# A change to a kernel

A Trainium2 kernel in raw Bass. Each change is traced through the code before it is run; then its result is given, and at the end why.

## The inputs

From the reference program:

~~~python
D_MODEL = 1024
BATCH = 1
SEQ = 512
DEPTH = 1
N_META = 16
EPS = 1e-6
ROPE_THETA = 10000.0
GLA_HEADS = 4
GLA_DK = 64
GLA_DV = 128
GLA_LOWRANK = 16
GLA_GATE_NORM = 16.0
GLA_CHUNK = 64
DSA_HEADS = 8
DSA_HD = 64
IDX_HEADS = 8
IDX_HD = 64
TOPK_MAX = 256
Q_BLOCK = 128
D_FF = 2816
GLA_WIDTH = GLA_HEADS * GLA_DV
DSA_WIDTH = DSA_HEADS * DSA_HD
MIX_WIDTH = GLA_WIDTH + DSA_WIDTH
IN_SIZES = (GLA_HEADS * GLA_DK, GLA_HEADS * GLA_DK, GLA_WIDTH, GLA_WIDTH, GLA_LOWRANK,
            DSA_WIDTH, DSA_WIDTH, DSA_WIDTH, IDX_HEADS * IDX_HD, IDX_HD, IDX_HEADS)
IN_COLS = sum(IN_SIZES)
kernel_name = "hymba_gla_dsa_macaron"
_drawn_inputs = setup_inputs
def setup_inputs(seed: int = 0) -> dict:
    key = jax.random.key(seed)
    ks = jax.random.split(key, 20)
    f32 = jnp.float32
    def w(k, shape, fan_in):
        return jax.random.normal(k, shape, f32) * (fan_in ** -0.5)
    def gain(k, shape):
        return 1.0 + 0.02 * jax.random.normal(k, shape, f32)
    return {
        "x": jax.random.normal(ks[0], (BATCH, SEQ, D_MODEL), f32),
        "meta_tokens": jax.random.normal(ks[1], (N_META, D_MODEL), f32),
        "ffn1_norm": gain(ks[2], (DEPTH, D_MODEL)),
        "ffn1_w_gate": w(ks[3], (DEPTH, D_MODEL, D_FF), D_MODEL),
        "ffn1_w_up": w(ks[4], (DEPTH, D_MODEL, D_FF), D_MODEL),
        "ffn1_w_down": w(ks[5], (DEPTH, D_FF, D_MODEL), D_FF),
        "mix_norm": gain(ks[6], (DEPTH, D_MODEL)),
        "w_in": w(ks[7], (DEPTH, D_MODEL, IN_COLS), D_MODEL),
        "gla_w_a2": w(ks[8], (DEPTH, GLA_LOWRANK, GLA_HEADS * GLA_DK), GLA_LOWRANK),
        "gla_b_a": 0.01 * jax.random.normal(ks[9], (DEPTH, GLA_HEADS * GLA_DK), f32),
        "gla_head_norm": gain(ks[10], (DEPTH, GLA_DV)),
        "w_out": w(ks[11], (DEPTH, MIX_WIDTH, D_MODEL), MIX_WIDTH),
        "ffn2_norm": gain(ks[12], (DEPTH, D_MODEL)),
        "ffn2_w_gate": w(ks[13], (DEPTH, D_MODEL, D_FF), D_MODEL),
        "ffn2_w_up": w(ks[14], (DEPTH, D_MODEL, D_FF), D_MODEL),
        "ffn2_w_down": w(ks[15], (DEPTH, D_FF, D_MODEL), D_FF),
        "final_norm": gain(ks[16], (D_MODEL,)),
    }
def setup_inputs(seed=0):
    import zlib
    import numpy as np
    out = dict(_drawn_inputs(seed))
    spreads = {}
    factors = {'ffn1_norm': 4.279,
     'mix_norm': 2.689,
     'gla_b_a': 8.0,
     'gla_head_norm': 6.431,
     'ffn2_norm': 7.825,
     'final_norm': 2.857}
    for name, (base, spread) in spreads.items():
        noise = np.random.default_rng([zlib.crc32(name.encode()), seed]).standard_normal(out[name].shape)
        drawn = base * np.exp(spread * noise) if base else spread * noise
        out[name] = __import__('jax').numpy.asarray(drawn.astype(out[name].dtype))
    for name, factor in factors.items():
        out[name] = (out[name] * factor).astype(out[name].dtype)
    return out
~~~

## The kernel

This version passes the check below. Parts that the changes do not touch are left out, as marked.

~~~python
import math
from contextlib import ExitStack
import concourse.bass as bass
from concourse import mybir
F32 = mybir.dt.float32
F32R = mybir.dt.float32r
U8 = mybir.dt.uint8
ALU = mybir.AluOpType
ACT = mybir.ActivationFunctionType
AX_X = mybir.AxisListType.X
P = 128
D = 1024
KT = D // P
META, SEQ = 16, 512
TOK = META + SEQ
HALF = TOK // 2
# ... lines 17 to 19 left out
GLA_HEADS, DK, DV = 4, 64, 128
HD = 64
HEADS = 8
TOPK = min(256, SEQ // 4)
# ... lines 24 to 29 left out
GROUPS = [(0, 8), (8, 8), (16, FT - 16)]
FFN_UNITS = 2 * FT + KT * len(GROUPS)
C_GQK, C_GV, C_GR, C_GA, C_DQK, C_DV, C_IQ, C_IK = 0, 512, 1024, 1536, 1552, 2576, 3088, 3600
N_GA, N_IKW, G_COL = 16, HD + HEADS, 96
M_IQ, M_IKW, M_GV, M_DQK, M_DV, M_GQK, M_GR, MIX_UNITS = 0, 4, 5, 9, 17, 21, 25, 29
N_DQK = 8
U_FFN1 = 0
U_MIX = U_FFN1 + FFN_UNITS
# ... lines 38 to 40 left out
BLK = [(0, TOPK)] + [(TOPK + 100 * i, 100) for i in range((TOK - TOPK) // 100)]
SEEN = [s + n for s, n in BLK]
MASK_AT = [sum(SEEN[:b]) for b in range(len(BLK))]
WIN = [(w, min(P, TOK - w)) for w in range(0, TOK, P)]
# ... lines 45 to 48 left out
RC_BLK = [4, 5, 6, 7, 8]
OUT_HALVES = [(4, 2), (4, 3), (4, 0), (4, 1), (0, 0), (0, 1), (0, 2), (0, 3)]
# ... lines 51 to 62 left out
def build(nc, x, meta, ffn1, ffn2, mix_norm, w_in, w_a2, b_a, head_norm, w_out, final_norm,
          cos_t, sin_t, out):
    ctx = ExitStack()
    with ctx:
        def sb(name, shape, dt=F32, scope=ctx):
            return scope.enter_context(nc.sbuf_tensor(name, shape, dt))
        def sem(name):
            return ctx.enter_context(nc.semaphore(name))
        ps = ctx.enter_context(nc.psum_tensor("ps", [P, 8, 512], F32))
# ... lines 72 to 81 left out
        ident = sb("ident", [P, P])
# ... lines 83 to 88 left out
        scrap = sb("scrap", [P, 1])
        n_orow = len(WIN) * GLA_HEADS
        pick = sb("pick", [P, 2 * n_orow - 1])
        ffn_scope = ExitStack()
        ah = sb("ah", [P, KT, TOK], F32R, ffn_scope)
        al = sb("al", [P, KT, TOK], F32R, ffn_scope)
        xin = sb("xin", [P, 5, D], F32, ffn_scope)
        ffn_scope.close()
        pja = sb("pja", [P, 8, TOK])
# ... lines 98 to 104 stand in the diff
        ikga = sb("ikga", [P, 2, TOK])
        ik, ga = ikga[:, 0, :], ikga[:, 1, :]
        gb = sb("gb", [P, 2, TOK])
        tri = sb("tri", [P, P])
        lvm = sb("lvm", [P, len(LEVELS), P], U8)
        S = t1[:, 0:GLA_HEADS * DV].rearrange("p (g n) -> p g n", g=GLA_HEADS)
        small = sb("small", [P, 112])
        rcol = small[:, 0:10]
        iwt = small[:, 16:48]
        orow = t0[0:len(WIN) * GLA_HEADS, 0:P]
        rout = small[:, 76:80]
        top8 = [small[:, 96:104], small[:, 104:112]]
        elast = small[:, 56:66]
        wa2 = sb("wa2", [N_GA, 2, P])
        iqs, iq_lo = ah, al[:, 0:4, :]
        index_scope = ExitStack()
        iks = sb("iks", [P, 2, TOK], F32R, index_scope)
        index_scope.close()
        gla_scope = ExitStack()
        xa = sb("xa", [P, 2, TOK], F32, gla_scope)
        xb = sb("xb", [P, 2, TOK], F32, gla_scope)
        gv = sb("gv", [P, 5, 512], F32, gla_scope)
        gla_scope.close()
# ... lines 128 to 137 stand in the diff
        oT = dv[:, :, :].rearrange("p c n -> p (c n)")[:, 0:4 * TOK].rearrange("p (a n) -> p a n", a=4)
        nba = small[:, 48:50]
        def at_win(w):
            width = WIN[w][1]
# ... lines 142 to 165 left out
        tok_turned, tok_kept, v_kept = sem("tok_turned"), sem("tok_kept"), sem("v_kept")
# ... lines 167 to 169 left out
        z_done, gate_neg, gate_abs, gate_exp, gate_ln, gate_g, gate_cum = (
            sem("z_done"), sem("gate_neg"), sem("gate_abs"), sem("gate_exp"), sem("gate_ln"), sem("gate_g"),
            sem("gate_cum"))
        zq_zero, picked = sem("zq_zero"), sem("picked")
        gqk_scaled, lv_diff, lv_exp, lv_x, lv_mm, at_done = (
            sem("gqk_scaled"), sem("lv_diff"), sem("lv_exp"), sem("lv_x"), sem("lv_mm"), sem("at_done"))
        kd_turned, kd_kept, s_mm, s_new, o_mm = (
            sem("kd_turned"), sem("kd_kept"), sem("s_mm"), sem("s_new"), sem("o_mm"))
        o_sq, o_sum, o_var, o_inv, o_rstd, gr_kept, gr_silu, o_spread, m_hi, m_lo = (
            sem("o_sq"), sem("o_sum"), sem("o_var"), sem("o_inv"), sem("o_rstd"), sem("gr_kept"),
# ... lines 180 to 187 stand in the diff
        g_hi, g_lo = sem("g_hi"), sem("g_lo")
        o_gated, o_normed, tri_done, nba_done = sem("o_gated"), sem("o_normed"), sem("tri_done"), sem("nba_done")
        at_act, h_early, out_even, sq2_done = sem("at_act"), sem("h_early"), sem("out_even"), sem("sq2_done")
# ... lines 191 to 203 left out
        def keep_x(eng, n):
            c, w = x_cols(n)
            eng.wait_ge(x_turned, n + 1)
            src = ps[:, n % 8, 0:4 * w].rearrange("p (k n) -> p k n", k=4)
            dst = h[:, 4 * (n % 2):4 * (n % 2) + 4, c:c + w]
            if n % 2 == 1:
                eng.activation(dst, src, ACT.Copy).then_inc(x_kept_act, 1)
            else:
                eng.tensor_copy(dst, src).then_inc(x_kept, 1)
        x_kept_act, sq0_done = sem("x_kept_act"), sem("sq0_done")
        def keep_y(eng, half):
            eng.wait_ge(rstd_done, 4)
            for t in range(4):
                eng.wait_ge(y_turned, 4 * half + t + 1)
                src, dst = ps[:, 4 * half + t, :], xin[:, t, 512 * half:512 * half + 512]
                if half:
                    eng.activation(dst, src, ACT.Copy, scale=rout[:, t:t + 1]).then_inc(y_kept_act, 1)
                else:
                    eng.tensor_scalar(dst, src, rout[:, t:t + 1], None, ALU.mult).then_inc(y_kept, 1)
# ... lines 223 to 254 left out
        def pe_mixer(pe, product, product_k, norm_product):
            for m in range(5):
# ... lines 257 to 260 left out
                rows = G_COL + N_GA if m == M_IKW else P
# ... lines 262 to 280 left out
            def out_mm(n, k, dd, c):
                k0, pair = OUT_HALVES[n]
# ... lines 283 to 338 left out
            for n, (b, hd) in enumerate(INDEX):
                q = index_pair(n)
                if n == 0:
                    pe.wait_ge(v_kept, 1)
# ... lines 343 to 347 left out
                else:
                    if n == 3:
                        pe.wait_ge(v_kept, 2)
                    pe.wait_ge(relu_done, n - 2)
                s, w = BLK[b]
                for a, (k0, kn) in enumerate(key_parts(b)):
                    kn = max(kn, 256)
# ... lines 355 to 376 left out
            for q in range(4):
                v_unit(M_DV, q, BLK)
            def fill_step(n):
                m, k = divmod(n, KT)
                u = U_MIX + FILL_UNITS[m]
                if k == 0:
                    pe.wait_ge(w_split, u + RING + 1)
                    if m == 0:
                        pe.wait_ge(v_kept, 4)
                    else:
                        fill_kept(pe, m - 1)
# ... lines 388 to 400 stand in the diff
                if t >= 2:
                    turn_free(pe, t - 2)
                for c in range(b + 1):
                    sc, wc = BLK[c]
# ... lines 405 to 429 stand in the diff
                    pe.wait_ge(w_split, u + RING + 1)
                for k in range(k0, k1):
                    mm = product_k(u % RING, 6, P, xh, xl, k, KT, k, 1)
                if k1 == KT:
                    mm.then_inc(w_used, 1)
            pe.wait_ge(q_roped, 8)
            pe.wait_ge(pj_kept, 5 + N_DQK)
# ... lines 437 to 461 stand in the diff
                for w in (2 * c, 2 * c + 1):
                    for t in range(2):
                        mm = pe.transpose(ps[:, c, (2 * (w % 2) + t) * P:(2 * (w % 2) + t + 1) * P],
                                          kdx[:, t, w * P:(w + 1) * P], ident[:, :])
                mm.then_inc(kd_turned, 1)
            n = 0
            for g in range(NLV):
# ... lines 469 to 471 left out
                else:
                    if g == 1:
                        gate_steps(2, 4, KT)
                        turn_kd(0)
                        turn_kd(1)
                    elif g == 2:
                        pe.wait_ge(gr_kept, 3)
                        gate_steps(3, 0, 4)
                    elif g == 3:
                        gate_steps(3, 4, KT)
# ... lines 482 to 484 left out
                        out_step(0, g - 4)
                    pe.wait_ge(lv_x, 3 * g)
                    if g == 2:
# ... lines 488 to 497 stand in the diff
                        s, width = WIN[w]
                        if g == 0:
                            for hd in range(GLA_HEADS):
# ... lines 501 to 511 left out
            pe.wait_ge(at_done, AT_DVE)
# ... lines 513 to 556 left out
            pe.wait_ge(o_gated, 2 * len(WIN))
# ... lines 558 to 580 left out
        def key_parts(b):
            n = SEEN[b]
            return [(0, n)] if n <= 512 else [(0, HALF), (HALF, n - HALF)]
        def key_view(ap, b):
            return ap if SEEN[b] <= 512 else halves(ap)
        def key_psum(b, w, bank):
            return ps[0:w, bank, 0:SEEN[b]] if SEEN[b] <= 512 else ps[0:w, bank:bank + 2, 0:HALF]
        o_square = [xb, gq]
        ATT_ORDER = [4, 3, 2, 1, 0]
        N_ATT = HEADS * len(BLK)
        def att_step(n):
# ... lines 592 to 598 stand in the diff
            if n_head % HEADS == 3 and n_head > HEADS:
                TURNS.append((False, n_head // HEADS - 1))
        TURNS.append((False, len(BLK) - 1))
        FILL_UNITS = [M_GQK, M_GQK + 1, M_GQK + 2, M_GQK + 3, M_GR, M_GR + 1]
        def fill_kept(eng, m):
            if m < 4:
                eng.wait_ge(gqk_scaled, m + 1)
            else:
                eng.wait_ge(gr_kept, m - 3)
        def by_dve(n):
            return n % 2 == 0
        def probs_kept(eng, n):
            eng.wait_ge(pt_dve if by_dve(n) else pt_act, n // 2 + 1)
        def turn_free(eng, t):
            is_head, n = TURNS[t]
# ... lines 614 to 620 stand in the diff
            eng.wait_ge(p_turned, n + 1)
            if n >= 3:
                eng.wait_ge(pv_done, n - 2)
            src, dst = ps[:, 4 + t % 2, 0:(b + 1) * w], pt[:, n % 3, 0:(b + 1) * w]
            if by_dve(n):
                eng.tensor_copy(dst, src).then_inc(pt_dve, 1)
            else:
                eng.activation(dst, src, ACT.Copy).then_inc(pt_act, 1)
# ... lines 629 to 635 stand in the diff
                act.activation(halves(dst), ps[0:rows, bank:bank + 2, 0:HALF], ACT.Copy).then_inc(pj_kept, 1)
            def keep_v(dst, m0, blocks, cols, first):
                act.wait_ge(w_used, U_MIX + m0 + 3 + RING + 1)
# ... lines 639 to 647 stand in the diff
                if m == 1:
                    root(1)
                if m < 4:
                    keep(2 * m, iq[:, m, :], P, U_MIX + m)
                elif m == 4:
                    keep(0, ik[0:HD, :], HD, U_MIX + m)
            for m in range(4):
                act.wait_ge(rope_done, m + 1)
                for e in range(2):
                    rows = slice(HD * e, HD * (e + 1))
                    act.activation(iqs[rows, 2 * m + e, :], iq[rows, m, :], ACT.Copy).then_inc(iq_his, 1)
            hi(U_MIX + M_GV + 2)
            act.wait_ge(rope_done, 5)
            act.activation(iks[0:HD, 0, :], ik[0:HD, :], ACT.Copy).then_inc(ik_his, 1)
# ... lines 662 to 674 left out
            for t in range(2):
                act.wait_ge(z_done, t + 1)
                z = ps[:, 4 + 2 * t:6 + 2 * t, 0:HALF]
                act.activation(halves(t01[:, t, :]), z, ACT.Relu, scale=-1.0, bias=nba[:, t:t + 1]).then_inc(gate_neg, 1)
                act.activation(halves(gb[:, t, :]), z, ACT.Abs, bias=ba[:, t:t + 1]).then_inc(gate_abs, 1)
            hi(u + 2)
            hi(u + 3)
            for r in range(N_DQK):
                if r >= 2:
                    hi(u + r + 2)
                keep(2 * (r % 4), pjb[:, r, :], P, u + r)
                if r == 1:
                    act.wait_ge(gate_abs, 2)
                    act.activation(gb[:, :, :], gb[:, :, :], ACT.Exp, scale=-1.0).then_inc(gate_exp, 1)
                if r == 2:
                    act.wait_ge(gate_exp, 1)
# ... lines 691 to 697 stand in the diff
            def probs(n):
# ... lines 699 to 729 stand in the diff
                    n = steps_before(g) + k
                    g4, c = GLA_HEADS * len(ws), ws[0] * GLA_HEADS * P
                    act.wait_ge(lv_mm, n + 1)
                    for m in range(P // (2 * b)):
                        rows = slice(2 * b * m, 2 * b * m + b)
                        src = ps[rows, lv_bank(n), 0:g4 * P // 2].rearrange("p (g m b) -> p g m b", g=g4, b=b)
                        dst = AT[rows, c:c + g4 * P].rearrange("p (g m a b) -> p g m a b", g=g4, a=2, b=b)
                        last = act.activation(dst[:, :, m, 1, :], src[:, :, m, :], ACT.Copy)
                    last.then_inc(at_act, 1)
            def kd_keep(c):
                act.wait_ge(kd_turned, c + 1)
                act.activation(kdt[:, 2 * c:2 * c + 2, :, :], ps[:, c, :].rearrange(
                    "p (w t n) -> p w t n", w=2, t=2), ACT.Copy).then_inc(kd_kept, 1)
# ... lines 743 to 745 left out
            for g in range(2, NLV):
# ... lines 747 to 749 left out
                if g == 5:
                    act.activation(qe, gb[:, :, :], ACT.Exp, scale=-1.0 / GATE_NORM).then_inc(qe_exp, 1)
                    act.activation(elast.rearrange("p (t w) -> p t w", t=2)[:, :, 0:FULL_WIN],
                                   gb[:, :, P - 1:FULL_WIN * P:P], ACT.Exp, scale=-1.0 / GATE_NORM).then_inc(el_exp, 1)
# ... lines 754 to 756 left out
            act.wait_ge(at_done, AT_DVE)
# ... lines 758 to 772 left out
            for hd in range(GLA_HEADS):
                act.wait_ge(o_normed, hd + 1)
                act.activation(ah[:, 4 + hd, META:TOK], oT[:, hd, META:TOK], ACT.Copy).then_inc(g_hi, 1)
            hi(U_OUT + 7)
            for d in range(KT):
# ... lines 778 to 782 left out
                act.activation(t01[:, d % 2, META:TOK], h[:, d, META:TOK], ACT.Square).then_inc(sq2_done, 1)
        def dve_mixer(dve, prep, prep_lo):
            dve.wait_ge(rstd_done, 2)
            dve.wait_ge(mix_loaded, 48)
            dve.tensor_tensor(cosr, cosr, rstd[:, :], ALU.mult).then_inc(tables_done, 1)
            dve.tensor_tensor(sinr, sinr, rstd[:, :], ALU.mult).then_inc(tables_done, 1)
# ... lines 789 to 817 left out
            for hd in range(HEADS):
                m, e = divmod(hd, 2)
                rows = slice(HD * e, HD * (e + 1))
                dve.wait_ge(iq_his, hd + 1)
                dve.tensor_tensor(iq_lo[rows, m, :], iq[rows, m, :], iqs[rows, hd, :].bitcast(F32),
                                  ALU.subtract).then_inc(iq_los, 1)
            dve.wait_ge(w_used, U_MIX + M_GV + 3 + RING + 1)
            for b in range(2, len(WIN)):
                n = WIN[b][1]
                dve.tensor_scalar(gv[0:n, b, :], ps[0:n, V_BANKS[M_GV][b], :], rcol[0:n, RC_WIN[b]:RC_WIN[b] + 1], None,
                                  ALU.mult).then_inc(v_kept_dve, 1)
            for n, (b, hd) in enumerate(INDEX):
# ... lines 830 to 834 left out
                if hd == 0:
                    dve.tensor_scalar(sc, r, weight, None, ALU.mult).then_inc(acc_done, 1)
                else:
                    dve.wait_ge(acc_done, n - 1)
                    dve.scalar_tensor_tensor(out=sc, in0=r, scalar=weight, in1=sc, op0=ALU.mult,
                                             op1=ALU.add).then_inc(acc_done, 1)
            dve.wait_ge(acc_done, 32)
            for b in range(len(BLK)):
# ... lines 843 to 846 left out
                else:
                    dve.tensor_tensor(own, own, tri[0:w, 0:w], ALU.add).then_inc(tri_done, 1)
# ... lines 849 to 865 left out
            def select_end(pair):
                for c, top, sc in blocks(pair):
                    dve.wait_ge(top_taken, 2 * (pair + 1) * rounds + c + 1)
                    dve.tensor_scalar(sc, sc, TAKEN * 0.5, NEG, ALU.is_gt, ALU.mult).then_inc(mask_done, 1)
            for pair in range(2):
                with dve.Fori(0, rounds // 4) as i:
                    for j in range(4):
                        select(pair, j, i)
                select_end(pair)
            dve.wait_ge(mask_done, 5)
            dve.wait_ge(lv_step, 5 * len(LEVELS))
            def masked(n):
                b, hd, s, w = att_step(n)
# ... lines 879 to 900 stand in the diff
                dst = pja[:, 4 + m, :] if m < 4 else gr[(m - 4) // 2][:, m % 2, :]
                dve.wait_ge(w_used, U_MIX + unit + RING + 1)
                dve.scalar_tensor_tensor(out=halves(dst), in0=ps[:, bank:bank + 2, 0:HALF],
                                         scalar=DK ** -0.5 if m < 2 else 1.0, in1=halves(rstd[:, :]), op0=ALU.mult,
                                         op1=ALU.mult).then_inc(gqk_scaled if m < 4 else gr_kept, 1)
            def gate_work(n):
                if n == 1:
                    dve.wait_ge(gate_ln, 1)
                    dve.wait_ge(gate_neg, 2)
                    dve.tensor_tensor(t01[:, :, :], t01[:, :, :], gb[:, :, :], ALU.add).then_inc(gate_g, 1)
                elif 2 <= n < 2 + 2 * len(WIN):
                    t, (s, w) = (n - 2) // len(WIN), WIN[(n - 2) % len(WIN)]
                    dve.wait_ge(gate_g, 1)
                    dve.tensor_tensor_scan(gb[:, t, s:s + w], ones[:, 0:w], t01[:, t, s:s + w], 0.0, ALU.mult,
                                           ALU.add).then_inc(gate_cum, 1)
                elif 12 <= n < 16:
                    e, z = n % 2, zq[(n - 12) // 2]
                    dve.wait_ge(gate_cum, 2 * len(WIN))
                    dve.memset(z[64 * (1 - e):64 * (1 - e) + DK, :, e, :], 0.0).then_inc(zq_zero, 1)
                elif n == 25:
                    for t in range(2):
                        b3 = gb[:, t, 0:FULL_WIN * P].rearrange("p (w n) -> p w n", n=P)
                        x3 = kdx[:, t, :].rearrange("p (w n) -> p w n", n=P)
                        dve.tensor_tensor(x3, b3[:, :, P - 1:P].broadcast_to([P, FULL_WIN, P]), b3,
                                          ALU.subtract).then_inc(kd_diff, 1)
                elif n == 28:
                    dve.wait_ge(kd_exp, 1)
                    dve.wait_ge(gqk_scaled, 4)
                    for t in range(2):
                        dve.tensor_tensor(kdx[:, t, :], kdx[:, t, :], gk[:, t, 0:FULL_WIN * P],
                                          ALU.mult).then_inc(kd_ready, 1)
            def level_diff(g):
                if g >= 3:
                    dve.wait_ge(lv_mm, steps_before(g - 1))
                b5, x5 = lv_ap(gb, g), lv_ap(xbuf[g % 2], g)
                s = LEVELS[g - 1]
                ref = b5[:, :, :, 0, s - 1:s].broadcast_to([P, 2, b5.shape[2], s])
# ... lines 938 to 966 stand in the diff
                x5, k5, q5 = lv_ap(xbuf[g % 2], g), lv_ap(gk, g), lv_ap(gq, g)
                m, b = x5.shape[2], LEVELS[g - 1]
                for e in range(2):
                    rows = slice(64 * e, 64 * e + DK)
                    z = zq[g % 2][rows, :, e, 0:m * b].rearrange("p t (m b) -> p t m b", b=b)
                    dve.tensor_tensor(z, x5[rows, :, :, 1, :], q5[rows, :, :, 1, :], ALU.mult).then_inc(lv_x, 1)
                dve.tensor_tensor(x5[:, :, :, 0, :], x5[:, :, :, 0, :], k5[:, :, :, 0, :], ALU.mult).then_inc(lv_x, 1)
            def level_take(g):
                for k, ws in enumerate(lv_steps(g)):
# ... lines 976 to 979 left out
                    if g == 0:
                        src = ps[0:width, bank:bank + 2, 0:2 * width].rearrange("p e (t n) -> p t e n", t=2)
                        sel = ident[0:width, 0:width].unsqueeze(1).unsqueeze(1).broadcast_to([width, 2, 2, width])
                        dve.tensor_tensor(at_win(w), src, sel, ALU.mult).then_inc(at_done, 1)
                    else:
                        b, g4 = LEVELS[g - 1], GLA_HEADS * len(ws)
                        dve.wait_ge(at_done, n)
                        src = ps[0:width, bank, 0:g4 * width // 2].rearrange("p (g m b) -> p g m b", g=g4, b=b)
# ... lines 988 to 991 left out
                        dve.copy_predicated(dst[:, :, :, 1, :], sel, src).then_inc(at_done, 1)
            level_take(0)
            for g in range(1, NLV):
# ... lines 995 to 1001 left out
                if g == 5:
                    dve.wait_ge(qe_exp, 1)
                    dve.tensor_tensor(qe, qe, gq, ALU.mult).then_inc(qe_ready, 1)
# ... lines 1005 to 1008 left out
            def add_early(d):
                dve.wait_ge(w_used, U_OUT + (d - 4) // 2 + RING + 1)
                part = h[:, d, META:TOK]
                dve.tensor_tensor(part, ps[:, EARLY_BANK[d], :], part, ALU.add).then_inc(h_early, 1)
# ... lines 1013 to 1082 left out
        def _(sp):
# ... lines 1084 to 1100 left out
            def ffn_loads(weights, u0):
                _, w_gate, w_up, w_down = weights
# ... lines 1103 to 1183 left out
        def _(pool):
            pool.sem_inc(w_split, RING)
            pool.memset(ident[:, :], 0.0).then_inc(c_zero, 1)
# ... lines 1187 to 1193 left out
            def lo(u, i=None):
                slot = u % RING
                pool.wait_ge(w_hi, at(i, RING, u + 1))
                pool.tensor_tensor(wl[:, slot, :], raw[:, slot, :], wh[:, slot, :].bitcast(F32),
                                   ALU.subtract).then_inc(w_split, 1)
# ... lines 1199 to 1211 left out
            for n, s in enumerate(LEVELS):
# ... lines 1213 to 1230 left out
                                   channel_multiplier=-1).then_inc(lv_step, 1)
                steps += 1
                pool.wait_ge(lv_step, steps)
                pool.tensor_copy(lvm[:, n, :], scratch).then_inc(lv_step, 1)
# ... lines 1235 to 1241 stand in the diff
            for n in range(8):
                lo(U_MIX + M_DQK + 3 + n)
                pool.wait_ge(swapped[5 + n], 64)
                s = sw[:, n % 4, :]
                pool.tensor_tensor(s, s, sinr, ALU.mult).then_inc(q_sin, 1)
                pool.tensor_tensor(pjb[:, n, :], pjb[:, n, :], cosr, ALU.mult).then_inc(q_cos, 1)
                pool.wait_ge(q_sin, n + 1)
                pool.wait_ge(q_cos, n + 1)
                pool.tensor_tensor(pjb[:, n, :], pjb[:, n, :], s, ALU.add).then_inc(q_roped, 1)
            lo(U_MIX + M_DV + 3)
# ... lines 1252 to 1261 left out
        def _(act):
            def hi(u, i=None):
                slot = u % RING
                if u == U_MIX + M_IKW:
                    act.wait_ge(ikw_loaded, 16)
                if i is None and u >= U_END:
                    return
                act.wait_ge(w_in_slot[slot], at(i, 16, 16 * (u // RING + 1)))
                act.wait_ge(w_used, at(i, RING, u + 1))
                act.activation(wh[:, slot, :], raw[:, slot, :], ACT.Copy).then_inc(w_hi, 1)
            def prep_hi(norm, d, h_count):
                act.wait_ge(h_done, h_count + 1)
                tk = tokens_of(norm)
                act.activation(xh[:, d, tk], h[:, d, tk], ACT.Copy, scale=gains[:, norm, d:d + 1]).then_inc(x_hi, 1)
# ... lines 1276 to 1279 left out
            def ffn(u0, number, norm):
# ... lines 1281 to 1284 left out
                for f0, cnt in GROUPS:
# ... lines 1286 to 1293 left out
                    first = 1 if f0 == 0 else 0
# ... lines 1295 to 1303 left out
                    last = f0 == GROUPS[-1][0]
                    for d in range(KT):
# ... lines 1306 to 1308 left out
                        elif last:
                            act.wait_ge(sq_done, 3 * KT + d + 1)
                            act.activation(h[:, d, tk], h[:, d, tk], ACT.Copy,
                                           scale=gains[:, 3, d:d + 1]).then_inc(y_done, 1)
# ... lines 1313 to 1336 left out
        def _(dve):
# ... lines 1338 to 1370 left out
            def ffn(u0, number, norm):
# ... lines 1372 to 1376 left out
                for f0, cnt in GROUPS:
# ... lines 1378 to 1398 left out
                    last = f0 == GROUPS[-1][0]
# ... lines 1400 to 1442 left out
        def _(pe):
# ... lines 1444 to 1465 left out
            def ffn(u0, number, norm):
# ... lines 1467 to 1470 left out
                for f0, cnt in GROUPS:
# ... lines 1472 to 1486 left out
                    first = 1 if f0 == 0 else 0
# ... lines 1488 to 1569 left out
~~~

## The check

Each version is built for the chip and then run in the instruction-level simulator with its race detector on. The run must end, and the outputs must be finite and agree with the reference within bounds. A version can fail by a data race, a semaphore race, a deadlock, NaN or inf, wrong values, a read of memory that it has not written, or a refusal by the build. The simulator fills memory that was never written with NaN and refuses most reads of bytes that still belong to an earlier tile.

## Change 1, to the kernel above

~~~diff
--- before.py
+++ after.py
@@ -98,7 +98,7 @@
         iq = sb("iq", [P, 4, TOK])
         sw = sb("sw", [P, 4, TOK])
         pjb = sb("pjb", [P, 8, TOK])
-        dv = sb("dv", [P, 5, HEADS * (HD + 1)])
+        dv = sb("dv", [P, 5, HEADS * HD])
         mask = sb("mask", [P, sum(SEEN)])
         cs = sb("cs", [P, 2, TOK])
         cosr, sinr = cs[:, 0, :], cs[:, 1, :]
@@ -128,10 +128,10 @@
         lg = sb("lg", [P, 4, TOK])
         sw_flat = sw[:, :, :].rearrange("p a n -> p (a n)")
         pt = sw_flat[:, 0:3 * 512].rearrange("p (a n) -> p a n", a=3)
-        onat = sw_flat[:, 3 * 512:3 * 512 + HEADS * HD]
-        dv_heads = dv[:, :, :].rearrange("p c (h d) -> p c h d", d=HD + 1)
+        ospread = sw_flat[:, 3 * 512:3 * 512 + 512]
         stat = small[:, 66:76]
-        rinv = small[:, 80:88]
+        psum_of = [small[:, 16:24], small[:, 24:32]]
+        rinv = [small[:, 32:40], small[:, 40:48]]
         gq, gk = pja[:, 4:6, :], pja[:, 6:8, :]
         gr = [cs[:, :, :], pjb[:, 6:8, :]]
         AT = pjb[:, 0:4, :].rearrange("p a n -> p (a n)")
@@ -180,8 +180,8 @@
             sem("gr_silu"), sem("o_spread"), sem("m_hi"), sem("m_lo"))
         qk_done, lg_done, exp_done = sem("qk_done"), sem("lg_done"), sem("exp_done")
         p_turned, pt_dve, pt_act = sem("p_turned"), sem("pt_dve"), sem("pt_act")
-        pv_done, sum_inv, o_scaled, n_turned = sem("pv_done"), sem("sum_inv"), sem("o_scaled"), sem("n_turned")
-        dv_ones = sem("dv_ones")
+        pv_done, sum_inv, o_scaled = sem("pv_done"), sem("sum_inv"), sem("o_scaled")
+        r_spread, r_kept, tail_done, tail_min = sem("r_spread"), sem("r_kept"), sem("tail_done"), sem("tail_min")
         kd_ready, qe_ready, kd_diff, kd_exp, qe_exp, el_exp, s_zero = (
             sem("kd_ready"), sem("qe_ready"), sem("kd_diff"), sem("kd_exp"), sem("qe_exp"), sem("el_exp"),
             sem("s_zero"))
@@ -388,13 +388,23 @@
                 mm = product_k(u % RING, 0, P, xh, xl, k, KT, k, 1)
                 if k == KT - 1:
                     mm.then_inc(w_used, 1)
-            def logits(n):
-                b, hd, s, w = att_step(n)
-                pair, e = hd // 2, HD * (hd % 2)
-                for a, (k0, kn) in enumerate(key_parts(b)):
-                    mm = pe.matmul(ps[0:w, qk_bank(n) + a, 0:kn], pjb[e:e + HD, pair, s:s + w],
-                                   pjb[e:e + HD, 4 + pair, k0:k0 + kn], start=True, stop=True)
-                mm.then_inc(qk_done, 1)
+            def logits(p):
+                for n in (2 * p, 2 * p + 1):
+                    b, hd, s, w = att_step(n)
+                    pair, e = hd // 2, HD * (hd % 2)
+                    pe.matmul(ps[0:w, qk_bank(n), 0:main_keys(b)], pjb[e:e + HD, pair, s:s + w],
+                              pjb[e:e + HD, 4 + pair, 0:main_keys(b)], start=True, stop=True).then_inc(qk_done, 1)
+            def tails(e):
+                b, _, s, w = att_step(0)
+                if e == 0:
+                    pe.wait_ge(v_kept, 6)
+                else:
+                    pe.wait_ge(tail_done, 1)
+                for hd in range(e, HEADS, 2):
+                    rows = slice(HD * e, HD * (e + 1))
+                    mm = pe.matmul(ps[0:w, TAIL_BANK, tail_cols(hd)], pjb[rows, hd // 2, s:s + w],
+                                   pjb[rows, 4 + hd // 2, 512:TOK], start=True, stop=True)
+                mm.then_inc(tail_done, 1)
             def turn_probs(n, t):
                 b, hd, s, w = att_step(n)
                 pe.wait_ge(exp_done, n + 1)
@@ -405,25 +415,36 @@
                     mm = pe.transpose(ps[0:wc, 4 + t % 2, c * w:(c + 1) * w], lg[0:w, n % 4, sc:sc + wc],
                                       ident[0:w, 0:w])
                 mm.then_inc(p_turned, 1)
-            def values(n):
+            def values(p):
+                n = 2 * p
                 b, hd, s, w = att_step(n)
+                i = n // HEADS
+                if n == 0:
+                    pe.wait_ge(v_kept, 7)
+                if hd == 0 and i == 1:
+                    pe.wait_ge(lg_done, HEADS)
+                if hd == 0 and i >= 2:
+                    pe.wait_ge(o_scaled, i - 1)
                 probs_kept(pe, n)
-                if hd == 0 and n:
-                    pe.wait_ge(o_scaled, n // HEADS)
-                c0 = (hd % 4) * (HD + 1)
+                probs_kept(pe, n + 1)
+                o = ps[:, pv_bank(i), (hd // 2) * w:(hd // 2 + 1) * w]
                 for c in range(b + 1):
                     wc = BLK[c][1]
-                    mm = pe.matmul(ps[0:w, 2 + hd // 4, c0:c0 + HD + 1], pt[0:wc, n % 3, c * w:(c + 1) * w],
-                                   dv_heads[0:wc, c, hd, :], start=(c == 0), stop=(c == b))
-                mm.then_inc(pv_done, 1)
-            def turn_out(i, t):
+                    for e in range(2):
+                        mm = pe.matmul(o[HD * e:HD * (e + 1), :], dv[0:wc, c, (hd + e) * HD:(hd + e + 1) * HD],
+                                       pt[0:wc, (n + e) % 3, c * w:(c + 1) * w], start=(c == 0), stop=(c == b))
+                        if c == b:
+                            mm.then_inc(pv_done, 1)
+            def spread_sums(i, t):
                 s, w = BLK[ATT_ORDER[i]]
-                pe.wait_ge(o_scaled, i + 1)
+                pe.wait_ge(sum_inv, i + 1)
                 turn_free(pe, t - 2)
-                for j in range(4):
-                    mm = pe.transpose(ps[:, 4 + t % 2, j * w:(j + 1) * w], onat[0:w, j * P:(j + 1) * P],
-                                      ident[0:w, 0:w])
-                mm.then_inc(n_turned, 1)
+                for hd in range(HEADS):
+                    e, j = HD * (hd % 2), hd // 2
+                    mm = pe.matmul(ps[e:e + HD, 4 + t % 2, j * w:(j + 1) * w],
+                                   rinv[i % 2][0:w, hd:hd + 1].broadcast_to([w, HD]), ident[0:w, 0:w],
+                                   start=True, stop=True)
+                mm.then_inc(r_spread, 1)
             def gate_steps(m, k0, k1):
                 u = U_MIX + M_GR + m
                 if k0 == 0:
@@ -437,25 +458,25 @@
             logits(0)
             for k in range(KT):
                 fill_step(k)
-            for t, (is_head, n) in enumerate(TURNS):
-                if not is_head:
-                    if n == len(BLK) - 1:
-                        pe.wait_ge(lg_done, N_ATT)
-                        gate_steps(2, 0, 2)
-                        values(N_ATT - 1)
-                        gate_steps(2, 2, 4)
-                    turn_out(n, t)
-                    continue
-                if n + 1 < N_ATT:
-                    pe.wait_ge(lg_done, n + 1 if n + 1 <= HEADS else n)
-                    logits(n + 1)
-                if n == 0:
-                    pe.wait_ge(v_kept, 7)
-                    pe.wait_ge(dv_ones, 1)
-                else:
-                    values(n - 1)
-                fill_step(KT + n)
-                turn_probs(n, t)
+                if k in (1, 2):
+                    tails(k - 1)
+            for p in range(PAIRS):
+                if p + 1 < PAIRS:
+                    pe.wait_ge(lg_done, 2 * p + 2)
+                    logits(p + 1)
+                fill_step(KT + 2 * p)
+                if p:
+                    values(p - 1)
+                fill_step(KT + 2 * p + 1)
+                for n in (2 * p, 2 * p + 1):
+                    turn_probs(n, TURNS.index((True, n)))
+                if p % 4 == 1 and p > 4:
+                    spread_sums(p // 4 - 1, TURNS.index((False, p // 4 - 1)))
+            pe.wait_ge(lg_done, N_ATT)
+            gate_steps(2, 0, 2)
+            values(PAIRS - 1)
+            spread_sums(len(BLK) - 1, len(TURNS) - 1)
+            gate_steps(2, 2, 4)
             def turn_kd(c):
                 pe.wait_ge(kd_ready, 2)
                 pe.wait_ge(at_done, 3)
@@ -488,10 +509,12 @@
                         pe.wait_ge(kd_kept, 2)
                     pe.wait_ge(at_done, steps_before(max(g - 1, 1)))
                 for k, ws in enumerate(lv_steps(g)):
-                    if g == 0 and k == 1:
-                        pe.wait_ge(m_lo, len(BLK))
+                    if g == 0 and k == 0:
+                        fill_kept(pe, 5)
+                    elif g == 0 and k == 1:
+                        pe.wait_ge(r_kept, len(BLK))
                     elif g == 0 and k == 2:
-                        fill_kept(pe, 5)
+                        pe.wait_ge(o_scaled, len(BLK))
                     elif g == 0 and k >= 3:
                         pe.wait_ge(at_done, k - 2)
                     for w in ws:
@@ -592,7 +615,15 @@
             b = ATT_ORDER[n // HEADS]
             return (b, n % HEADS) + BLK[b]
         def qk_bank(n):
-            return 6 if n < HEADS else 6 + n % 2
+            return 6 + n % 2
+        def main_keys(b):
+            return min(SEEN[b], 512)
+        PAIRS = N_ATT // 2
+        TAIL_BANK, TAIL = 3, TOK - 512
+        def tail_cols(n):
+            return slice(TAIL * n, TAIL * (n + 1))
+        def pv_bank(i):
+            return 2 + i % 2
         TURNS = []
         for n_head in range(N_ATT):
             TURNS.append((True, n_head))
@@ -614,7 +645,7 @@
             if is_head:
                 probs_kept(eng, n)
             else:
-                eng.wait_ge(m_lo, n + 1)
+                eng.wait_ge(r_kept, n + 1)
         def keep_probs(eng, n):
             b, hd, s, w = att_step(n)
             t = TURNS.index((True, n))
@@ -629,7 +660,7 @@
         def lv_bank(n):
             g = STEPS[n][0]
             k = n - steps_before(g)
-            return (2, 4, 0)[k % 3] if g == 0 else (2, 3, 4)[k] if g % 2 else (0, 1, 5)[k]
+            return (0, 4, 2)[k % 3] if g == 0 else (2, 3, 4)[k] if g % 2 else (0, 1, 5)[k]
         def act_mixer(act, hi, prep_hi, root):
             def keep(bank, dst, rows, u, i=None):
                 act.wait_ge(w_used, at(i, 4, u + RING + 1))
@@ -639,9 +670,6 @@
                 act.wait_ge(tok_kept, 4)
                 for b, (s, n) in enumerate(blocks[0:first]):
                     src, to = ps[0:n, V_BANKS[m0][b], :], dst[0:n, b]
-                    if m0 == M_DV:
-                        src = src.rearrange("p (h d) -> p h d", d=HD)
-                        to = to[:, :, 0:HD]
                     act.activation(to, src, ACT.Copy, scale=rcol[0:n, cols[b]:cols[b] + 1]).then_inc(v_kept, 1)
             for m in range(5):
                 hi(U_MIX + m + 2)
@@ -691,7 +719,7 @@
                     act.activation(gb[:, :, :], gb[:, :, :], ACT.Ln, bias=1.0).then_inc(gate_ln, 1)
             for q in range(4):
                 hi(U_MIX + M_DV + q + 2)
-            keep_v(dv_heads, M_DV, BLK, RC_BLK, 5)
+            keep_v(dv[:, :, :], M_DV, BLK, RC_BLK, 5)
             hi(U_MIX + M_GQK + 2)
             hi(U_MIX + M_GQK + 3)
             act.activation(scrap[:, :], scrap[:, :], ACT.Exp).then_inc(scrap_done, 1)
@@ -699,31 +727,46 @@
                 b, hd, s, w = att_step(n)
                 row = lg[0:w, n % 4, 0:SEEN[b]]
                 act.wait_ge(lg_done, n + 1)
-                act.activation(row, row, ACT.Exp, scale=-1.0, bias=stat[0:w, n % 4:n % 4 + 1]).then_inc(exp_done, 1)
+                i = n // HEADS
+                if n % HEADS == 0 and i >= 2:
+                    act.wait_ge(sum_inv, i - 1)
+                act.activation(row, row, ACT.Exp, scale=-1.0, bias=stat[0:w, n % 4:n % 4 + 1],
+                               accum_out=psum_of[i % 2][0:w, n % HEADS:n % HEADS + 1]).then_inc(exp_done, 1)
+            def keep_spread(i):
+                w = BLK[ATT_ORDER[i]][1]
+                t = TURNS.index((False, i))
+                act.wait_ge(r_spread, i + 1)
+                if i:
+                    act.wait_ge(m_lo, i)
+                act.activation(ospread[:, 0:4 * w], ps[:, 4 + t % 2, 0:4 * w], ACT.Copy).then_inc(r_kept, 1)
+            def out_hi(i):
+                s, w = BLK[ATT_ORDER[i]]
+                act.wait_ge(o_scaled, i + 1)
+                act.activation(ah[:, 0:4, s:s + w], ospread[:, 0:4 * w].rearrange("p (j n) -> p j n", j=4),
+                               ACT.Copy).then_inc(m_hi, 1)
             def level_exp(g):
                 act.wait_ge(lv_diff, 2 * g)
                 part = xbuf[g % 2][:, :, 0:TOK if TOK % (2 * LEVELS[g - 1]) == 0 else FULL_WIN * P]
                 act.activation(part, part, ACT.Exp, scale=-1.0 / GATE_NORM).then_inc(lv_exp, 1)
             probs(0)
-            for is_head, n in TURNS:
-                if is_head:
-                    if n + 1 < N_ATT:
-                        probs(n + 1)
-                    if not by_dve(n):
-                        keep_probs(act, n)
-                    if n % KT == 1:
-                        hi(U_MIX + M_GR + n // KT)
+            probs(1)
+            for p in range(PAIRS):
+                for n in (2 * p, 2 * p + 1):
+                    if n + 2 < N_ATT:
+                        probs(n + 2)
                     if n == 26:
                         act.wait_ge(kd_diff, 2)
                         act.activation(kdx, kdx, ACT.Exp, scale=-1.0 / GATE_NORM).then_inc(kd_exp, 1)
-                else:
-                    if n == len(BLK) - 1:
-                        level_exp(1)
-                    s, w = BLK[ATT_ORDER[n]]
-                    t = TURNS.index((False, n))
-                    act.wait_ge(n_turned, n + 1)
-                    act.activation(ah[:, 0:4, s:s + w], ps[:, 4 + t % 2, 0:4 * w].rearrange(
-                        "p (j n) -> p j n", j=4), ACT.Copy).then_inc(m_hi, 1)
+                keep_probs(act, 2 * p + 1)
+                if p > 4 and p % 4 == 2:
+                    out_hi(p // 4 - 1)
+                if p > 4 and p % 4 == 1:
+                    keep_spread(p // 4 - 1)
+                if p % 4 == 0:
+                    hi(U_MIX + M_GR + p // 4)
+            keep_spread(len(BLK) - 1)
+            out_hi(len(BLK) - 1)
+            level_exp(1)
             def level_take(g):
                 b = LEVELS[g - 1]
                 for k, ws in enumerate(lv_steps(g)):
@@ -879,22 +922,37 @@
                 dve.wait_ge(qk_done, n + 1)
                 if n >= 4:
                     dve.wait_ge(p_turned, n - 3)
-                src = ps[0:w, qk_bank(n), 0:SEEN[b]] if SEEN[b] <= 512 else ps[0:w, qk_bank(n):qk_bank(n) + 2, 0:HALF]
-                dve.tensor_tensor_reduce(out=key_view(lg[0:w, n % 4, 0:SEEN[b]], b), in0=src,
-                                         in1=key_view(mask[0:w, MASK_AT[b]:MASK_AT[b] + SEEN[b]], b), scale=-HD ** -0.5,
-                                         scalar=3.0e38, op0=ALU.add, op1=ALU.min,
+                m = main_keys(b)
+                first = 3.0e38
+                if m < SEEN[b]:
+                    first = stat[0:w, 4 + n % 4:5 + n % 4]
+                    dve.wait_ge(tail_done, 2)
+                    dve.tensor_tensor_reduce(out=lg[0:w, n % 4, m:SEEN[b]], in0=ps[0:w, TAIL_BANK, tail_cols(hd)],
+                                             in1=mask[0:w, MASK_AT[b] + m:MASK_AT[b] + SEEN[b]], scale=-HD ** -0.5,
+                                             scalar=3.0e38, op0=ALU.add, op1=ALU.min,
+                                             accum_out=first).then_inc(tail_min, 1)
+                    dve.wait_ge(tail_min, n + 1)
+                dve.tensor_tensor_reduce(out=lg[0:w, n % 4, 0:m], in0=ps[0:w, qk_bank(n), 0:m],
+                                         in1=mask[0:w, MASK_AT[b]:MASK_AT[b] + m], scale=-HD ** -0.5,
+                                         scalar=first, op0=ALU.add, op1=ALU.min,
                                          accum_out=stat[0:w, n % 4:n % 4 + 1]).then_inc(lg_done, 1)
+            def invert_sums(i):
+                w = BLK[ATT_ORDER[i]][1]
+                dve.wait_ge(exp_done, HEADS * (i + 1))
+                if i >= 2:
+                    dve.wait_ge(r_spread, i - 1)
+                dve.reciprocal(rinv[i % 2][0:w, :], psum_of[i % 2][0:w, :]).then_inc(sum_inv, 1)
             def scale_out(i):
+                w = BLK[ATT_ORDER[i]][1]
+                dve.wait_ge(pv_done, HEADS * (i + 1))
+                dve.wait_ge(r_kept, i + 1)
+                dve.tensor_tensor(ospread[:, 0:4 * w], ps[:, pv_bank(i), 0:4 * w], ospread[:, 0:4 * w],
+                                  ALU.mult).then_inc(o_scaled, 1)
+            def out_lo(i):
                 s, w = BLK[ATT_ORDER[i]]
-                o = ps[0:w, 2:4, 0:4 * (HD + 1)].rearrange("p a (h d) -> p a h d", d=HD + 1)
-                r = rinv[0:w, :].rearrange("p (a h) -> p a h", a=2)
-                dve.wait_ge(pv_done, HEADS * (i + 1))
-                dve.reciprocal(r.unsqueeze(3), o[:, :, :, HD:HD + 1]).then_inc(sum_inv, 1)
-                if i:
-                    dve.wait_ge(n_turned, i)
-                dve.wait_ge(sum_inv, i + 1)
-                dve.tensor_tensor(onat[0:w, :].rearrange("p (a h d) -> p a h d", a=2, d=HD), o[:, :, :, 0:HD],
-                                  r.unsqueeze(3).broadcast_to([w, 2, 4, HD]), ALU.mult).then_inc(o_scaled, 1)
+                dve.wait_ge(m_hi, i + 1)
+                dve.tensor_tensor(al[:, 0:4, s:s + w], ospread[:, 0:4 * w].rearrange("p (j n) -> p j n", j=4),
+                                  ah[:, 0:4, s:s + w].bitcast(F32), ALU.subtract).then_inc(m_lo, 1)
             def keep_fill(m):
                 unit = M_GQK + m
                 bank = 6 if m > 5 else 0
@@ -938,29 +996,30 @@
                 dve.tensor_tensor(x5[:, :, :, 0, :], ref, b5[:, :, :, 0, :], ALU.subtract).then_inc(lv_diff, 1)
                 dve.tensor_tensor(x5[:, :, :, 1, :], b5[:, :, :, 1, :], ref, ALU.subtract).then_inc(lv_diff, 1)
             masked(0)
-            for is_head, n in TURNS:
-                if is_head:
-                    if n % KT == 0:
-                        keep_fill(n // KT)
-                    if n + 1 < N_ATT:
-                        masked(n + 1)
-                    gate_work(n)
-                    if n % HEADS == 0 and n:
-                        scale_out(n // HEADS - 1)
-                    if by_dve(n):
-                        keep_probs(dve, n)
-                else:
-                    if n == len(BLK) - 1:
-                        keep_fill(5)
-                        dve.wait_ge(p_turned, N_ATT)
-                        dve.wait_ge(gate_cum, 2 * len(WIN))
-                        level_diff(1)
-                        scale_out(n)
-                    s, w = BLK[ATT_ORDER[n]]
-                    t = TURNS.index((False, n))
-                    dve.wait_ge(m_hi, n + 1)
-                    dve.tensor_tensor(al[:, 0:4, s:s + w], ps[:, 4 + t % 2, 0:4 * w].rearrange(
-                        "p (j n) -> p j n", j=4), ah[:, 0:4, s:s + w].bitcast(F32), ALU.subtract).then_inc(m_lo, 1)
+            masked(1)
+            for p in range(PAIRS):
+                if p % 4 == 0:
+                    keep_fill(p // 4)
+                for n in (2 * p, 2 * p + 1):
+                    if n + 2 < N_ATT:
+                        masked(n + 2)
+                if p > 3 and p % 4 == 0:
+                    invert_sums(p // 4 - 1)
+                gate_work(2 * p)
+                gate_work(2 * p + 1)
+                keep_probs(dve, 2 * p)
+                if p > 4 and p % 4 == 2:
+                    scale_out(p // 4 - 1)
+                if p > 4 and p % 4 == 3:
+                    out_lo(p // 4 - 1)
+            last = len(BLK) - 1
+            invert_sums(last)
+            keep_fill(5)
+            dve.wait_ge(p_turned, N_ATT)
+            dve.wait_ge(gate_cum, 2 * len(WIN))
+            level_diff(1)
+            scale_out(last)
+            out_lo(last)
             dve.wait_ge(gqk_scaled, 4)
             def level_x(g):
                 dve.wait_ge(lv_exp, g)
@@ -1235,7 +1294,6 @@
                 steps += 1
             run(1 + len(LEVELS), U_MIX + 6 - 1 - len(LEVELS))
             pool.wait_ge(h_done, H_OUT)
-            pool.memset(dv_heads[:, :, :, HD:HD + 1], 1.0).then_inc(dv_ones, 1)
             run(U_MIX + 6, M_DQK - 6)
             for n in range(3):
                 lo(U_MIX + M_DQK + n)
~~~

### Trace

1. Hunks in order.
 - `dv` loses its ones columns: 5×520 words become 5×512.
 - `ospread` takes the place of `onat` (sw words 1536..2047). `psum_of` and `rinv` sit at `small` columns 16..47.
 - Semaphores `n_turned` and `dv_ones` go; `r_spread`, `r_kept`, `tail_done` and `tail_min` come.
 - PE: `logits` by pairs, `tails` in bank 3, `values` transposed into bank 2 or 3, `spread_sums` in bank 4 or 5, and a new loop over `PAIRS`.
 - PE level 0: new waits per k. Helpers: `qk_bank`, `main_keys`, `pv_bank`, `turn_free`. `lv_bank` for g == 0 goes from (2, 4, 0) to (0, 4, 2).
 - ACT: `keep_v` without rearrange, `accum_out`, `keep_spread`, `out_hi`, new loop.
 - DVE: split `masked`, `invert_sums`, new `scale_out`, `out_lo`, new loop. Pool: the ones memset goes.

2. Space. `dv` shrinks by 160 bytes per partition and everything after it moves down. `xin` (5120 words) lies over `pjb` (4224) and the first 896 words of `dv`, still inside 2560. `oT` needs 2112 words of `dv`, which fits. `ospread` ends at 2048 of 2112, and 4·w is at most 512.

3. Do `psum_of` and `rinv` overwrite live `iwt`? The `iwt` weights are read by the DVE index steps, which end at `dve.wait_ge(acc_done, 32)`. ACT's first accumulator write waits on `lg_done` 1, incremented later on that queue, so they are dead. `stat` uses columns 0..3 and 4..7 of its ten, so the tail minima are separate from the final ones.

4. Tails. SEEN = 128, 228, 328, 428, 528, so only block 4 has a tail of 16 keys. `tails(0)` uses rows 0..63 and `tails(1)` rows 64..127, both in bank 3. Two row tiles of one tiling mode in one bank and quadrant may not overlap, and `pe.wait_ge(tail_done, 1)` separates them. Eight tails fill 128 columns. `masked` waits for `tail_done` 2, writes `first`, and waits for `tail_min` n+1 before using it as a scalar. The Trainium skill (VectorE page) allows a [P, 1] scalar operand. Bank 3 is next written by `values` at i = 1, which waits for `lg_done` 8, after all eight tail reads. `V_BANKS` is left out, so the choice of `v_kept` 6 is not checkable here.

5. Does the lost `v_kept` 7 ahead of `turn_probs(0)` matter for bank 4? It waits for `exp_done` 1, and ACT issues that Exp after `keep_v`. ACT is a strict FIFO and the kernel already lets `last.then_inc(at_act, 1)` speak for earlier activations. `values(0)` waits for 7 itself before reading `dv`.

6. Logits. Pair p+1 writes banks 6 and 7 after `lg_done` 2p+2, so both reads of pair p are over. Its two row tiles use different banks. `masked(n)` reuses `lg` slot n%4 after `p_turned` n-3, which also follows the exp that reads `stat`.

7. `values`, n = 0: head 0 goes to partitions 0..63 and head 1 to 64..127 of bank 2. The groups interleave over c but lie in different quadrants. The PSUM page of the Trainium skill says a first matmul clears bits only in the quadrants written, so neither group loses its sum. Pair 1 starts when pair 0 is complete. Bank 2 again at n = 16 waits for `o_scaled` 1; n = 24 waits for 2 and n = 32 for 3, each the prior user of that bank.

8. Pipeline trips.
 - p = 0: `logits(1)` after `lg_done` 2; DVE has done masked 0 and 1, then `keep_fill(0)` releases `fill_step(8)`.
 - p = 5: turns 10, 11, then `spread_sums(0)` at t = 12 in bank 4, after `sum_inv` 1 (DVE p = 4). ACT `keep_spread(0)` gives `r_kept` 1.
 - p = 6: turn 13 (t = 14) waits for `r_kept` 1, available. DVE `scale_out(0)` has `pv_done` 8 and `r_kept` 1, ACT `out_hi(0)` follows, DVE `out_lo(0)` at p = 7.
 - p = 19: fill step 47 ends the six units. `out_lo(3)` gives `m_lo` 4, which `keep_spread(4)` needs. No cycle appears. `keep_probs(2p)` needs `pv_done` 2p-2, given by `values(p-2)` before the turn.

9. Sums. `psum_of` at i = 2 waits for `sum_inv` 1; `rinv` at i = 2 waits for `r_spread` 1. The spread matmul yields sum_k rinv[k]·ident[k, j] = rinv[j] on 64 rows, matching the head layout of `values`. The product equals the old transposed output.

10. Level 0 bank order. One step per window is indicated by the use of `at_win(w)`, `k % 3` and waits of k-2; `WIN` has five windows, the first four 128 wide. New banks: k = 0 → 0,1; k = 1 → 4,5; k = 2 → 2,3; k = 3 → 0,1; k = 4 → 4,5. Entry waits: `fill_kept(pe, 5)` frees 0,1; `r_kept` 5 frees 4,5; `o_scaled` 5 frees 2,3. Step 3 waits for `at_done` 1 and step 4 for `at_done` 2, which fit the reuse inside the level.

11. Who touches banks 0 and 1 next? At g == 1 PE runs `gate_steps(2, 4, KT)`, then `turn_kd(0)` and `turn_kd(1)`, whose transposes write `ps[:, c, ...]`, banks 0 and 1, all 512 columns. The guard is `pe.wait_ge(at_done, 3)`. In the old order (2, 4, 0) banks 0,1 belonged to k = 2 alone, whose read gives `at_done` 3. In the new order k = 3 also owns them, and DVE reads `ps[0:width, bank:bank + 2, 0:2 * width]` there, finishing with `at_done` 4.

12. Does anything else hold PE back until `at_done` 4? The full wait `pe.wait_ge(at_done, steps_before(max(g - 1, 1)))` comes after the `turn_kd` calls. `kd_ready` 2 comes from DVE at n = 28, long before. Steps 3 and 4 require only 1 and 2. The printed `gate_steps` body waits on `w_split` for a weight unit, and its start for m = 2 was earlier. Lines 469 to 471 are left out, though the explicit 3 would be pointless beneath a stronger wait. Thus DVE's read of window 3 in banks 0,1 and PE's kd transposes there have no order: same bytes, same banks.

13. Weighing. The attention rewrite holds in every place traced, with the scalar operand and accumulator forms as the smaller uncertainty. The rotated `lv_bank` leaves `turn_kd` guarded by a count that belongs to the old order. The race detector should report the PE write against the DVE read in PSUM bank 0 (or 1), whatever the timing; no earlier fault was found.

Verdict before the run: it fails with a data race (chance of passing: 8 in 100).

### Result

The version failed with a data race.

~~~text
PsumBankConflict: PSUM bank conflict (core 0): PE WRITE(ps) and the earlier DVE READ(ps) both use PSUM bank 0, partitions 0-31, and nothing orders them: the earlier instruction is DVE instruction #554 and engine PE is only synchronized with DVE instructions through #553.
Prior Instruction I-3175 : DVE TensorTensor wait:S[lv_mm]>=4 out=[dt.float32@pjb_set+1536:[[4224, 128], [1, 512]]] in=[dt.float32@ps_set:[[4096, 128], [128, 2], [512, 2], [1, 128]], dt.float32@ident_set:[[128, 128], [0, 2], [0, 2], [1, 128]]] op=AluOpType.mult  update:S[at_done]++1
Current Instruction I-7317 :  PE Matmult wait:S[at_done]>=3 out=[dt.float32@ps_set:[[4096, 128], [1, 128]]] in=[dt.float32@ident_set:[[128, 128], [1, 128]], dt.float32@mask_set+616:[[1640, 128], [1, 128]]] start_tensor_calc=True stop_tensor_calc=True is_transpose=True tile_size=(128, 128) tile_position=(0, 0) 
~~~

## Trying a fix

Step 11 found this fault. The message's DVE #554 waits on `lv_mm` 4 and reads window 3 in bank 0; the PE transpose from `turn_kd(0)` waits only for `at_done` 3, reached by #553. The repair must count the fourth read.

~~~diff
--- before.py
+++ after.py
@@ -480,5 +480,5 @@
             def turn_kd(c):
                 pe.wait_ge(kd_ready, 2)
-                pe.wait_ge(at_done, 3)
+                pe.wait_ge(at_done, 4)
                 for w in (2 * c, 2 * c + 1):
                     for t in range(2):
~~~

With `at_done` 4, the reads of windows 0 and 3 in banks 0 and 1 precede both transposes. PE has already issued all five level 0 steps, so the larger count cannot close a wait cycle. Level 1 waits for 5 before it writes banks 2 to 4, and level 2 waits for `kd_kept` 2. The risk left is a second fault hidden by this one, most likely in an omitted overlay or a later bank order. Chance of passing: 86 in 100.

The patched version passed the check.

The run confirms that the count of 4 orders PE's transposes after DVE's read of window 3, and that the check finds no further fault; the patched version was not run on a chip. The patch cures the fault. It gives up only the overlap of these transposes with that read, which was the race itself. The forecast's counts within level 0 assume one step per window, since `lv_steps` is left out.

## Why change 1 failed

The rule is in the PSUM page of the Trainium skill and in the message: two engines on one bank and quadrant must be ordered. Before the change the same 3 sufficed, because the order (2, 4, 0) left banks 0,1 to window 2 alone.

The page says such an overlap on trn2 raises `PSUM_COLLISION` and spoils reads; the transposes would also overwrite unread products. On a chip the results could be wrong if the two overlap or the transposes come first (not run).

The trace in hindsight. The verdict before the run was right. Step 11 decided it, by setting the new bank owners against the fixed 3 in `turn_kd`; step 12 found no printed wait that reaches 4 earlier.

Step 12 rested partly on the left-out lines 469 to 471; the message settles that doubt. Step 10 inferred one window per level-0 step, which the output offset of the read in the message supports. Step 4 left `V_BANKS` open, and step 13 the new operand forms; the patched version, with only the count changed, passed the check, so neither fails it there.

To carry over. When a PSUM bank rotation is reordered, find the last step that now owns each bank, and recount every hard-coded semaphore wait of later users of those banks, including users in lines the change leaves alone.
